# A change to a kernel

A Trainium2 kernel in raw Bass. Each change is traced through the code before it is run; then its result is given, and at the end why.

## The inputs

From the reference program:

~~~python
D_MODEL = 1024
BATCH = 1
SEQ = 512
DEPTH = 2
GRID_W = 64
CTX_LEN = 256
N_BRANCH = 4
BRANCH_W = D_MODEL // 2
GDN_HEADS = 4
GDN_DK = BRANCH_W // GDN_HEADS
GDN_DV = BRANCH_W // GDN_HEADS
GDN_CONV = 4
GDN_CHUNK = 64
HY_W = BRANCH_W
HY_ORDER = 2
HY_CONV = 3
HY_EMB = 33
HY_BANDS = (HY_EMB - 1) // 2
HY_FH = 64
HY_DECAY_TARGET = 1e-2
HY_FAST_PCT = 0.3
HY_SLOW_PCT = 1.5
HY_MIN_DECAY = math.log(HY_DECAY_TARGET) / HY_SLOW_PCT
HY_MAX_DECAY = math.log(HY_DECAY_TARGET) / HY_FAST_PCT
GQA_HEADS = 4
GQA_KV = 2
GQA_HD = BRANCH_W // GQA_HEADS
DIFF_HEADS = 4
DIFF_HD = BRANCH_W // DIFF_HEADS
DIFF_QK = DIFF_HD // 2
Q_BLOCK = 128
ROPE_THETA = 10000.0
EPS = 1e-6
ALPHA = (2.0 * DEPTH) ** 0.25
BETA = (8.0 * DEPTH) ** -0.25
N_IN = (3 * GDN_HEADS * GDN_DK + 4 * GDN_HEADS + BRANCH_W + 4 * HY_W + 2 * GQA_HEADS * GQA_HD + 2 * GQA_KV * GQA_HD
        + 4 * DIFF_HEADS * DIFF_QK + DIFF_HEADS * DIFF_HD + BRANCH_W + N_BRANCH * D_MODEL)
F32 = jnp.float32
~~~

The reference program's inputs, by name, type and shape:

~~~text
x: float32 [1, 512, 1024]
c: float32 [1, 1024]
ctx: float32 [1, 256, 1024]
c_ctx: float32 [1024]
w_ada: float32 [2, 1024, 3072]
b_ada: float32 [2, 3072]
w_in: float32 [2, 1024, 11792]
gdn_conv: float32 [2, 4, 1536]
gdn_a_log: float32 [2, 2, 4]
gdn_dt_bias: float32 [2, 2, 4]
gdn_norm: float32 [2, 128]
hy_conv: float32 [2, 3, 1536]
hy_w1: float32 [2, 33, 64]
hy_b1: float32 [2, 64]
hy_w2: float32 [2, 64, 64]
hy_b2: float32 [2, 64]
hy_w3: float32 [2, 64, 64]
hy_b3: float32 [2, 64]
hy_w4: float32 [2, 64, 2048]
hy_freq: float32 [2, 64]
hy_bias: float32 [2, 2, 512]
gqa_qn: float32 [2, 128]
gqa_kn: float32 [2, 128]
diff_lam: float32 [2, 4, 64]
diff_norm: float32 [2, 128]
w_br: float32 [2, 4, 512, 1024]
w_out: float32 [2, 1024, 1024]
ln_g: float32 [2, 1024]
ln_b: float32 [2, 1024]
~~~

## The kernel

This version passes the check below. Parts that the changes do not touch are left out, as marked.

~~~python
import math
from contextlib import ExitStack
import numpy as np
import concourse.bass as bass
from concourse import mybir
D = 1024
LAT, CTX = 512, 256
TOK = LAT + CTX
DEPTH = 2
BW = D // 2
HEADS, HD = 4, 128
KV = 2
# ... lines 13 to 16 left out
ALPHA = (2.0 * DEPTH) ** 0.25
P = 128
KT = D // P
LT, CT = LAT // P, CTX // P
NT = LT + CT
BT = BW // P
# ... lines 23 to 28 stand in the diff
PAR_GC, PAR_HC, PAR_QN, PAR_KN, PAR_GN, PAR_DN, PAR_AL, PAR_DT, PAR_LAM, PAR_B, PAR_FR, NPAR = (
    0, 48, 84, 85, 86, 87, 88, 96, 104, 360, 363, 364)
C_ID, C_LE, C_GT, C_GE, C_LT, C_ONE, C_SWAP, C_EPS = range(8)
# ... lines 32 to 34 left out
ALU, ACT, AX = mybir.AluOpType, mybir.ActivationFunctionType, mybir.AxisListType
# ... lines 36 to 49 left out
def opening(l):
    if l == 0:
        yield "net", 0, 0
        for q in range(4):
            yield "ada", 0, q
        yield "net", 1, 0
# ... lines 56 to 59 left out
        yield "net", 2, 0
# ... lines 61 to 139 left out
    yield "put", 0, 0
# ... lines 141 to 145 left out
    yield "put", 0, 1
# ... lines 147 to 156 left out
    yield "put", 1, 0
    yield "blk", 1, 1
    yield "u", 5, 0
    yield "u", 6, 0
    yield "u", 7, 0
# ... lines 162 to 176 stand in the diff
                if h and 1 <= at < (4 if l == 0 else 3):
                    yield "nrm", at - 1, 0
# ... lines 179 to 191 stand in the diff
    s = []
    for kind, a, b in opening(l):
        if kind == "ada":
# ... lines 195 to 197 left out
    for n, b in enumerate(BRANCHES):
        gates = [("w", O_MG + D * n + P * d) for d in range(8)]
        if b == "gdn":
            s += [("w", O_GDN + P * j) for j in range(12)] + gates[:7]
        if b == "hyena":
            first = [O_HY + 1024, O_HY, O_HY + 512]
            s += [("w", first[0])]
            for o in range(2):
                s += [("w", first[o] + P * j) for j in range(1, 4)] + [gates.pop(0)]
                for kind, st, m in convolution(l):
                    if kind == "gate":
                        s += [gates.pop(0)]
                    elif kind == "next":
                        s += [("w", first[o + 1])]
                    else:
                        s += [(kind, st, m)]
            s += [("w", first[2] + P * j) for j in range(1, 4)] + gates[:1]
# ... lines 215 to 227 left out
RAW_DUE = [16 * sum(RAW_DMAS[s % RAW:s + 1:RAW]) for s in range(len(STREAM))]
INV_AT = [i for i, x in enumerate(STREAM) if x[1] == "inv"]
LAYER_AT = [sum(x[0] < l for x in STREAM) for l in range(DEPTH)]
class Lane:
    def __init__(self, eng, sems):
        self.eng, self.sems = eng, sems
        self.made, self.due, self.pieces, self.owner = {}, {}, 0, {}
    def done(self, ins, name):
        ins.then_inc(self.sems[name], 1)
        self.made[name] = self.made.get(name, 0) + 1
    def own(self, name):
        self.eng.wait_ge(self.sems[name], self.made[name])
    def step(self, ins, name):
        self.done(ins, name)
        self.own(name)
    def take(self, name, n=1):
        self.due[name] = self.due.get(name, 0) + n
        self.eng.wait_ge(self.sems[name], self.due[name])
# ... lines 246 to 254 left out
def trunk(nc, A, out):
    es = ExitStack()
    with es:
        def sb(name, shape, dt=f32, stack=es):
            return stack.enter_context(nc.sbuf_tensor("t_" + name, shape, dt))
        names = ("stream_used", "w_hi", "w_ready", "fence_pe", "fence_act", "fence_dve", "act_step", "dve_step",
                 "ada_silu", "ada_row", "ada_t", "ada_mod",
                 "f_mlp", "f_arg", "f_sin", "f_h4", "f_sd", "f_w4", "f_fo", "f_oc", "f_stage",
                 "ln_var", "ln_sd", "ln_n", "ln_x", "ln_t", "ln_u", "ln_split",
# ... lines 264 to 269 left out
                 "on_ss", "on_sd", "on_x", "on_t", "on_ok",
                 "mg_sil", "mg_y", "mg_sg", "mg_br", "mg_acc", "gl_mm", "gl_ev",
                 "hy_z1", "hy_tr", "hy_z", "hy_fo", "hy_oc", "hy_ps", "hy_h", "hy_y", "hy_inv",
# ... lines 273 to 279 stand in the diff
        raw_ld = [es.enter_context(nc.semaphore(f"raw_ld{i}")) for i in range(RAW)]
        ht_ld = [es.enter_context(nc.semaphore(f"ht_ld{i}")) for i in range(3)]
        hs_ld = [es.enter_context(nc.semaphore(f"hs_ld{i}")) for i in range(2)]
# ... lines 283 to 285 left out
        logits = nc.dram_tensor("gate_logits", (DEPTH, 4, KT, P, TOK), f32, kind="Internal").ap()
        ps = es.enter_context(nc.psum_tensor("ps", [P, 8, 512], f32))
# ... lines 288 to 292 left out
        with ExitStack() as m:
            early = sb("early", [P, KT * TOK], stack=m)
        u_hi = sb("u_hi", [P, KT, TOK], f32r)
        with ExitStack() as m:
            u_lo = sb("u_lo", [P, KT, TOK], f32r, m)
        net = sb("net", [P, KT * TOK])
        acc = sb("acc", [P, KT * TOK])
        acc_f = acc[:, :].rearrange("p (k t) -> p k t", k=KT)
        acc_t = acc[:, :].rearrange("p (i d) -> p i d", i=NT)
# ... lines 302 to 309 left out
        grow = sb("grow", [2, D])
        sel = sb("sel", [2, 2, P])
        cs = sb("cs", [P, KT, 2])
        oT = sb("oT", [P, BT, TOK])
# ... lines 314 to 320 left out
        fz = net[0:33, 0:TOK]
        farg = net[0:64, TOK:2 * TOK]
        fk = net[0:64, 2 * TOK:3 * TOK]
        fmid = net[0:64, 3 * TOK:4 * TOK]
        mlpw = net[0:64, 4 * TOK:4 * TOK + 192]
        oT_flat = oT[:, :, :].rearrange("p a b -> p (a b)")
        fact = net[0:64, 4 * TOK + 192:5 * TOK + 192]
        w4 = net[0:64, 5 * TOK + 192:5 * TOK + 192 + 2048]
        abT = oT_flat[0:16, 2048:2048 + TOK]
        m_buf = oT_flat[:, 0:2 * BW].rearrange("p (d w) -> p d w", d=2)
        g_gst = oT_flat[:, 2 * BW:4 * BW].rearrange("p (d w) -> p d w", d=2)
# ... lines 332 to 341 stand in the diff
        row0 = early[0:1, 4096:4096 + BW]
        w4d = early[0:64, 4608:5632].rearrange("p (o w) -> p o w", o=2)
        uf = oT_flat[:, 0:2 * TOK].rearrange("p (a t) -> p a t", a=2)
        with ExitStack() as m:
            qT, kT = sb("g_qT", [P, HEADS, TOK], stack=m), sb("g_kT", [P, HEADS, TOK], stack=m)
            gtok = sb("gtok", [P, NT, BW], stack=m)
            state = sb("state", [P, 2, BW], stack=m)
# ... lines 349 to 353 left out
            with ExitStack() as m2:
# ... lines 355 to 357 left out
                wab = sb("wab", [P, KT * 16], stack=m2)
                wab_hi, wab_lo = sb("wab_hi", [P, KT * 16], f32r, m2), sb("wab_lo", [P, KT * 16], f32r, m2)
            with ExitStack() as m2:
                grp = sb("grp", [P, 2, 7, BW], stack=m2)
        ktok = acc[:, 0:NT * BW].rearrange("p (i w) -> p i w", i=NT)
        vtok = acc[:, NT * BW:2 * NT * BW].rearrange("p (i w) -> p i w", i=NT)
        with ExitStack() as m:
            z = sb("z", [P, NT, BW], stack=m)
            y = sb("y", [P, 2, 4 * BW], stack=m)
            hring = sb("hring", [P, 2, 2, 2, BW], stack=m)
            hcv_all = sb("hcv", [P, 4 * BW], stack=m)
            h_odd = sb("h_odd", [P, 2, BW], stack=m)
            h_gst = sb("h_gst", [P, 2, BW], stack=m)
# ... lines 371 to 373 left out
        with ExitStack() as m:
            aq = sb("aq", [P, HEADS, TOK], stack=m)
            ak = sb("ak", [P, HEADS, TOK], stack=m)
            av = sb("av", [P, NT, BW], stack=m)
            atok = sb("atok", [P, NT, BW], stack=m)
# ... lines 379 to 386 left out
            a_gst = sb("a_gst", [P, 2, BW], stack=m)
        with ExitStack() as m:
            b_hi, b_lo = sb("b_hi", [P, BT, TOK], f32r, m), sb("b_lo", [P, BT, TOK], f32r, m)
            sil = sb("sil", [P, 2, TOK], stack=m)
# ... lines 391 to 402 stand in the diff
        def tiles(full):
            return NT if full else LT
        def streams(l):
            return ((0, 0, LT), (1, LT, CT))[:2 - l]
# ... lines 407 to 416 left out
        def filter_inputs(l):
            yield w4, A["hy_w4"][l]
            for t0, nt in ((0, LT), (LT, CT)):
# ... lines 420 to 424 left out
        def residual(l, i):
            src = A["h1"] if l else A["x"] if i < LT else A["ctx"]
            r0 = P * (i if l or i < LT else i - LT)
# ... lines 428 to 433 stand in the diff
        FENCES = 10
        HS_DONE = (6, 10)
        def groups(l):
# ... lines 437 to 452 left out
        def items(l):
            return [(h, q) for h in range(HEADS) for q in range(tiles(l == 0))]
        def keys(q):
            return (0, TOK) if q < LT else (LAT, TOK)
# ... lines 457 to 461 left out
        def gate_units(l):
            return KT * len(segs(l == 0))
        WOVEN, LAST_TILES = KT - 1, 2
# ... lines 465 to 477 left out
        def _(sp):
            at, spectra = [0], [0]
            def load(dst, src, name):
                sp.dma_start(dst, src).then_inc(sems[name], 16)
            def pieces(n):
                for _ in range(n):
                    s = at[0]
                    if s >= RAW:
                        if IS_RAW[s - RAW]:
                            sp.wait_ge(sems["stream_used"], s - RAW + 1)
                        else:
                            sp.wait_ge(sems["w_ready"], CONV_OF[s - RAW] + 1)
                    x, dst = source(STREAM[s]), raw[:, s % RAW, :]
                    if STREAM[s][1] == "fwd":
                        nt = CT if STREAM[s][2] else LT
                        x = x.rearrange("p (c t f) -> p c t f", c=2, t=nt)
                        y = dst[:, 0:2 * nt * P].rearrange("p (r c h f) -> p r c h f", r=2, c=2, h=nt // 2)
                        for half in range(2):
                            for r in range(2):
                                sp.dma_start(y[64 * half:64 * half + 64, r, :, :, :], x[r:P:2, :, half:nt:2, :])\
                                    .then_inc(raw_ld[s % RAW], 16)
                    elif STREAM[s][1] == "inv" and STREAM[s][2]:
                        sp.dma_start(dst[:, 0:2 * CTX], x).then_inc(raw_ld[s % RAW], 16)
                    else:
                        sp.dma_start(dst, x).then_inc(raw_ld[s % RAW], 16)
                    at[0] += 1
            def fenced(n):
                for w in ("pe", "act", "dve"):
                    sp.wait_ge(sems["fence_" + w], n)
            def spectrum(l, st, o, m):
                i = spectra[0]
                if i >= 2:
                    sp.wait_ge(sems["hy_h"], i - 1)
                for a in range(2):
                    sp.dma_start(hring[:, i % 2, :, a, :], A["hs"][l, st, o, 2 * m + a]).then_inc(hs_ld[i % 2], 16)
                spectra[0] += 1
            def skip_tile(l, i):
                n = (NT if l else 0) + i
                if i >= 3:
                    sp.wait_ge(sems["wo_h"], n - 2)
                sp.dma_start(htile[:, n % 3, :], residual(l, i)).then_inc(ht_ld[n % 3], 16)
# ... lines 519 to 525 stand in the diff
                for a, b in segs(l == 0):
                    u = stored[0]
                    sp.wait_ge(sems["gl_ev"], u + 1)
                    stage = (g_gst, h_gst, a_gst, a_gst)[n]
                    sp.dma_start(logits[l, n, j, :, a:b], stage[:, u % 2, 0:b - a]).then_inc(gl_st[u % 2], 16)
                    stored[0] += 1
            def gate_loads(l, n):
                for i in range(2):
                    sp.wait_ge(gl_st[i], 16 * ((stored[0] + 1 - i) // 2))
                w = TOK if l == 0 else LAT
                for d in range(KT):
                    if d < WOVEN:
                        sp.dma_start(sg[:, d, 0:w], logits[l, n, d, :, 0:w]).then_inc(sg_ld[d // 4], 16)
# ... lines 539 to 544 left out
            def open_loads(l):
                for kind, a, b in opening(l):
                    if kind == "ada" and (a, b) in ((0, 3), (1, 0), (2, 0), (3, 0), (4, 0), (5, 0)):
                        if a >= 2:
                            sp.wait_ge(sems["ada_row"], 6 * l + a - 1)
                        elif a == 0 and l:
                            sp.wait_ge(sems["wo_t"], 2 * NT)
                        sp.dma_start(bada[:, a % 2, :], A["b_ada"][l][:, a * 512:(a + 1) * 512]).then_inc(bada_ld[a % 2], 16)
# ... lines 553 to 555 left out
            for l in range(DEPTH):
# ... lines 557 to 570 left out
                for i in range(2):
                    sp.wait_ge(hs_st[i], 16 * HS_DONE[l])
# ... lines 573 to 613 left out
                load(lng[:, :, :], A["ln"][l], "ld_ln")
                if l:
                    sp.wait_ge(sems["st_h"], 16 * NT)
# ... lines 617 to 620 left out
                for i in range(3, tiles(l == 0)):
# ... lines 622 to 624 left out
            sp.wait_ge(sems["st_h"], 16 * (NT + LT))
        @block.gpsimd
        def _(pool):
            for c, s in enumerate(CONV_AT):
                pool.wait_ge(sems["w_hi"], c + 1)
                pool.tensor_tensor(wlo[:, c % CONV, :], raw[:, s % RAW, :], whi[:, c % CONV, :].bitcast(f32),
# ... lines 631 to 637 stand in the diff
        @block.tensor
        def _(pe):
            ln = Lane(pe, sems)
            at, nslot, spectra, freed, owner = [0], [0], [0], {}, {}
            def claim(*banks):
                for b in banks:
                    if b in owner:
                        name, n = owner.pop(b)
                        pe.wait_ge(sems[name], n)
            def lend(name, *banks):
                freed[name] = freed.get(name, 0) + 1
                for b in banks:
                    owner[b] = (name, freed[name])
            def piece():
                s = at[0]
                at[0] += 1
# ... lines 654 to 659 left out
            def mm3(o, lh, ll, rh, rl, first, last):
                pe.matmul(o, lh, rh, start=first, stop=False)
                pe.matmul(o, lh, rl, start=False, stop=False)
                return pe.matmul(o, ll, rh, start=False, stop=last)
            def heads(bank, lhs, rhs):
                for h in range(HEADS):
                    c = slice(h * P, (h + 1) * P)
                    last = pe.matmul(ps[:, bank, c], lhs(h, c), rhs(h, c), start=True, stop=True)
                return last
            def turn(bank, src):
                for h in range(HEADS):
                    last = pe.transpose(ps[:, bank, h * P:(h + 1) * P], src[:, h * P:(h + 1) * P], ident)
                return last
            def project(full, reader, first=False):
                i = nslot[0] % 2
                nslot[0] += 1
                claim(2 * i, 2 * i + 1)
                hi, lo = piece()
                for k in range(KT):
                    if first:
                        ln.take("ln_split")
                    for a, b in segs(full):
                        last = mm3(slot(i)[:, a:b], hi[:, k * P:(k + 1) * P], lo[:, k * P:(k + 1) * P],
                                   u_hi[:, k, a:b], u_lo[:, k, a:b], k == 0, k == KT - 1)
                ln.done(last, "stream_used")
                lend(reader, 2 * i, 2 * i + 1)
            def gate_steps(l, banks):
                x = 0
                for j in range(WOVEN):
                    hi, lo = piece()
                    for a, b in segs(l == 0):
                        bank = banks[x % len(banks)]
# ... lines 692 to 851 left out
            def gdn_scan(l):
# ... lines 853 to 880 left out
                def within_chunk(d):
                    ln.take("g_at_ok")
                    claim(6)
                    ln.done(heads(6, lambda h, c: grp[:, d, 6, c], lambda h, c: grp[:, d, 0, c]), "g_oa")
                    lend("g_o2", 6)
# ... lines 886 to 889 left out
                for t in range(NT):
                    cc = [chunk(t, d) for d in range(2)]
                    outs = [l == 0 or c < LT for c in cc]
                    for lv in range(1, LEVELS):
# ... lines 894 to 937 left out
                        if lv == 2:
                            for d in range(2):
                                if outs[d]:
                                    ln.take("g_a")
                                    claim(3 * d)
# ... lines 943 to 947 left out
                    for d in range(2):
# ... lines 949 to 951 left out
                        claim(B + 2)
# ... lines 953 to 955 left out
                    for d in range(2):
                        B, tok = 3 * d, slice(cc[d] * P, (cc[d] + 1) * P)
                        if outs[d]:
                            claim(B)
# ... lines 960 to 963 left out
                    for d in range(2):
                        ln.take("g_vn_ok")
                        if t + 1 < NT:
                            ln.take("g_ktail")
                            claim(3 * d + 2)
                            ln.done(heads(3 * d + 2, lambda h, c: ktail[:, d, c], lambda h, c: grp[:, d, 0, c]), "g_su")
                            lend("g_s", 3 * d + 2)
                    for d in range(2):
                        if outs[d] and (d == 0 or t + 1 == NT):
                            within_chunk(d)
                    yield
            def out_norm(l, tok):
# ... lines 976 to 984 stand in the diff
                ln.take("mg_y", BT)
                for p in range(4):
                    hi, lo = piece()
                    for dd in range(2):
                        i = 2 + dd
                        claim(2 * i, 2 * i + 1)
                        for k in range(BT):
                            for a, b in segs(full):
                                c0 = (dd * BT + k) * P
                                last = mm3(slot(i)[:, a:b], hi[:, c0:c0 + P], lo[:, c0:c0 + P],
                                           b_hi[:, k, a:b], b_lo[:, k, a:b], k == 0, k == BT - 1)
                        ln.done(last, "stream_used" if dd else "mg_br")
                        lend("mg_acc", 2 * i, 2 * i + 1)
            def hyena(l):
                full = l == 0
                def to_tok(o, j, conv):
# ... lines 1001 to 1004 left out
                    spread(lambda t: parity_block(hcv[:, j % 2, :], 0, LT, t) if t < LT else
                           parity_block(hcv[:, j % 2, :], LAT, CT, t - LT), tiles(full), 2, "hy_tr", "hy_z")
                gates = gate_steps(l, hyena_banks(l))
                project(full, "cv_done")
                for o in range(2):
                    for j in range(1, 4):
                        project(full, "cv_done")
# ... lines 1012 to 1016 left out
                    for kind, st, m in convolution(l):
                        t0, nt = (LT, CT) if st else (0, LT)
# ... lines 1019 to 1021 left out
                        elif kind == "next":
                            project(full, "cv_done")
# ... lines 1024 to 1057 left out
            def attend(l, diff):
# ... lines 1059 to 1092 left out
                def scores(n):
                    h, q = its[n]
                    ka, kb = keys(q)
                    for c in range(nh):
                        i = (n * nh + c) % 2
                        claim(2 * i, 2 * i + 1)
                        r = slice(64 * c, 64 * c + 64) if diff else slice(0, P)
# ... lines 1100 to 1105 left out
                def turn_probs(n):
                    nk = (keys(its[n][1])[1] - keys(its[n][1])[0]) // P
                    ln.take("at_norm")
                    claim(4, 5)
                    for t in range(nk):
                        last = pe.transpose(slot(2)[:, t * P:(t + 1) * P],
                                            prob[:, n * nh % (2 * nh), t * P:(t + 1) * P], ident)
                    ln.done(last, "at_pt")
                    lend("at_pt_ok", 4, 5)
                def weigh(n):
# ... lines 1116 to 1119 left out
                    claim(b)
# ... lines 1121 to 1130 left out
                def main():
# ... lines 1132 to 1135 left out
                    scores(0)
                    yield
                    for n in range(len(its)):
# ... lines 1139 to 1160 stand in the diff
                        h, n = a // 2, a % 2
                        if a == 0:
                            ln.take("wo_in", 2)
                        hi, lo = piece()
                        for x, i in enumerate(halves(l)[h]):
                            bank = out_bank(l, h, n, x)
                            if b == 0:
# ... lines 1168 to 1174 stand in the diff
                    if kind == "evac":
                        for x in range(len(halves(l)[a])):
                            lend("wo_t", out_bank(l, a, b, x))
            for l in range(DEPTH):
                open_layer(l)
                fence(ln, "pe")
                steps = gate_steps(l, scan_banks(l))
# ... lines 1182 to 1191 stand in the diff
                merge(l)
                fence(ln, "pe")
                attend(l, False)
                fence(ln, "pe")
# ... lines 1196 to 1205 stand in the diff
        def _(act):
            ln = Lane(act, sems)
            nslot, stage, high, units, odd, used = [0], [0], [0], [0], [0], [0]
            def split_next():
# ... lines 1210 to 1213 left out
                act.activation(whi[:, c % CONV, :], raw[:, s % RAW, :], ACT.Copy).then_inc(sems["w_hi"], 1)
# ... lines 1215 to 1228 left out
            def gate_evacs(l, banks, stage):
                x = 0
                for j in range(WOVEN):
                    for a, b in segs(l == 0):
                        bank, u = banks[x % len(banks)], units[0]
# ... lines 1234 to 1242 left out
                        ln.done(run(stage[:, u % 2, 0:b - a], ps[:, bank, 0:b - a], ACT.Copy), "gl_ev")
# ... lines 1244 to 1271 left out
            def run(o, i, f, **kw):
                return act.activation(o, i, f, **kw)
# ... lines 1274 to 1286 left out
            def open_layer(l):
                if l == 0:
# ... lines 1289 to 1291 left out
                    act.dma_start(sel[:, :, :], A["sel"]).then_inc(sems["ld_const"], 16)
# ... lines 1293 to 1295 left out
                for kind, a, b in opening(l):
                    if kind == "net":
                        sine(l, a)
                        if a == 1:
                            for i in range(NT):
                                act.dma_start(acc_t[:, i, :], residual(l, i)).then_inc(sems["ld_h"], 16)
# ... lines 1302 to 1314 left out
                    if kind == "put":
# ... lines 1316 to 1318 left out
                        for i in range(2):
                            act.dma_start(A["hs"][l, st, o, 2 * b + i],
                                          hstage[:, n % 2, i, :].rearrange("p (a b) -> p a b", a=2)).then_inc(hs_st[n % 2], 16)
# ... lines 1322 to 1326 left out
                    if kind == "stat":
                        if l:
                            ln.take("wo_out")
                            act.dma_start(A["h1"][P * a:P * a + P, :], acc_t[:, a, :]).then_inc(sems["st_h"], 16)
# ... lines 1331 to 1466 left out
            def merge(l, n):
                w = width(l == 0)
                for j in range(BT):
                    pieces_used()
                    s = next_slot()
                    if j >= 2:
                        act.wait_ge(sems["mg_y"], ln.due.get("mg_y", 0) + j - 1)
                    ln.done(run(sil[:, j % 2, 0:w], s[:, 0:w], ACT.Silu), "mg_sil")
                ln.due["mg_y"] = ln.due.get("mg_y", 0) + BT
                for d in range(WOVEN):
                    act.wait_ge(sg_ld[d // 4], (16 * (WOVEN - 4) if d // 4 else 64) * (4 * l + n + 1))
                    ln.done(run(sg[:, d, 0:w], sg[:, d, 0:w], ACT.Sigmoid), "mg_sg")
                pieces_used()
                ln.done(run(sg[:, WOVEN, 0:w], next_slot()[:, 0:w], ACT.Sigmoid), "mg_sg")
                pieces_used(4)
# ... lines 1482 to 1492 left out
            def hyena(l):
# ... lines 1494 to 1500 left out
                for o in range(2):
# ... lines 1502 to 1508 left out
                    for kind, st, m in convolution(l):
# ... lines 1510 to 1522 left out
                        else:
                            pieces_used(1, False)
                            if m == frequencies(st) - 1:
                                for j in range(4):
                                    o0 = inverse_at(st, j)
                                    ins = run(oT[:, j, t0 * P:(t0 + nt) * P].rearrange("p (s r) -> p r s", r=2),
# ... lines 1529 to 1536 left out
            def attend(l, diff):
# ... lines 1538 to 1593 left out
                def put(n):
                    nk = keys(its[n][1])[1] - keys(its[n][1])[0]
                    ln.take("at_pt")
                    if n >= 2:
                        act.wait_ge(sems["at_pv"], pv0 + n - 1)
                    ln.done(run(pT[:, n % 2, 0:nk], slot(2)[:, 0:nk], ACT.Copy), "at_pt_ok")
                pt0, pv0 = ln.due.get("at_pt", 0), ln.due.get("at_pv", 0)
                def main():
# ... lines 1602 to 1605 left out
                    exps(0)
                    yield
                    for n in range(len(its)):
# ... lines 1609 to 1616 stand in the diff
                ln.due["at_pv"] = pv0 + len(its)
# ... lines 1618 to 1633 stand in the diff
            for l in range(DEPTH):
                open_layer(l)
                fence(ln, "act")
# ... lines 1637 to 1642 left out
                merge(l, 0)
# ... lines 1644 to 1646 left out
                merge(l, 1)
# ... lines 1648 to 1650 left out
                merge(l, 2)
# ... lines 1652 to 1655 left out
                merge(l, 3)
# ... lines 1657 to 1659 left out
        def _(dve):
# ... lines 1661 to 1667 left out
            def tt(o, a, b, op):
                return dve.tensor_tensor(o, a, b, op)
# ... lines 1670 to 1673 left out
            def stt(o, a, s, b, op0, op1):
                return dve.scalar_tensor_tensor(out=o, in0=a, scalar=s, in1=b, op0=op0, op1=op1)
            def step(ins):
                ln.step(ins, "dve_step")
            def split(x, hi, lo, name):
                step(dve.tensor_copy(hi, x))
                ln.done(tt(lo, x, hi.bitcast(f32), ALU.subtract), name)
            def layer_stats(x, st, m, name):
                for a in range(2):
                    last = dve.bn_stats(st[:, a, :], x[:, a * 512:(a + 1) * 512])
                step(last)
                ln.done(dve.bn_aggr(m, st[:, :, :]), name)
            def reduced(l, at_slot):
# ... lines 1687 to 1690 left out
                step(ts(a, slot(at_slot)[0:64, 0:w], par[0:64, PAR_B + i:PAR_B + i + 1], par[0:64, PAR_FR:PAR_FR + 1],
                        ALU.add, ALU.mult))
                step(ts(k, a, 1.0 / (2 * math.pi), MAGIC, ALU.mult, ALU.add))
                step(ts(k, k, MAGIC, None, ALU.subtract))
                for c in TWO_PI_PARTS:
                    step(stt(a, k, -c, a, ALU.mult, ALU.add))
                ln.done(ts(a, a, 3.1415925, -3.1415925, ALU.min, ALU.max), "f_arg")
            def row(l, n):
                dve.wait_ge(bada_ld[n % 2], 16 * (3 * l + n // 2 + 1))
                dst = mrow[:, n % 2, :] if n < 4 else grow[:, (n - 4) * 512:(n - 3) * 512]
                ln.done(tt(dst, ps[0:2, 6 + n % 2, :], bada[:, n % 2, :], ALU.add), "ada_row")
            def modulation(n):
# ... lines 1703 to 1706 left out
                else:
                    ln.done(ts(mod[:, 4 * n:4 * n + 4, :], t, 1.0, None, ALU.add), "ada_mod")
# ... lines 1709 to 1711 left out
                ln.done(ts(nmr[:, n, i:i + 1], v[:, i, 0:1], r[:, i:i + 1], -1.0, ALU.mult, ALU.mult), "ln_n")
            def summed(l, i):
                n = (NT if l else 0) + i
# ... lines 1715 to 1720 stand in the diff
                ln.done(tt(x, x, lng[:, 0, :], ALU.mult), "wo_g")
            def sum_weights(l):
# ... lines 1723 to 1725 left out
                step(tt(w[:, :, 0, :], w[:, :, 0, :], w[:, :, 1, :], ALU.add))
                ln.done(dve.tensor_copy(w[:, :, 1, :], w4d), "f_w4")
            def open_layer(l):
                g = groups(l)
                dve.wait_ge(sems["ld_par"], 16 * (l + 1))
                def taps(x, t):
# ... lines 1732 to 1734 left out
                    ln.done(tt(y, ps[:, b0:b0 + 2, :], dec[:, t0 + t, :].unsqueeze(1).broadcast_to([P, 2, BW]), ALU.mult),
                            "f_sd")
                    if t == 0:
                        ln.own("f_sd")
                        step(tt(row0, y[0:1, 0, :], y[0:1, 1, :], ALU.add))
                        step(stt(y[0:1, 0, :], row0, 0.5, hyb[:, o * BW:(o + 1) * BW], ALU.mult, ALU.add))
                        step(ts(y[0:1, 1, :], row0, 0.5, None, ALU.mult))
                for kind, a, b in opening(l):
                    if kind == "net":
# ... lines 1744 to 1784 left out
            def conv(s, cv, full, taps, c0, signal):
                ln.take("cv_tap")
                todo = [(a, b, x) for x in range(taps) if x != 1 for a, b in segs(full)]
                for n, (a, b, x) in enumerate(todo):
                    w = par[:, c0 + x:c0 + x + 1]
                    if x == 0:
                        ins = stt(cv[:, a + 1:b], s[:, a:b - 1], w, cv[:, a + 1:b], ALU.mult, ALU.add)
                    else:
                        ins = stt(cv[:, a:b - x + 1], s[:, a + x - 1:b], w, cv[:, a:b - x + 1], ALU.mult, ALU.add)
# ... lines 1794 to 1869 left out
            def gdn_scan(l):
# ... lines 1871 to 1907 left out
                def within_chunk(t, d):
                    c = chunk(t, d)
                    if l == 0 or c < LT:
                        ln.take("g_oa")
                        ln.step(tt(gtok[:, c, :], ps[:, 6, :], gtok[:, c, :], ALU.add), "g_o2")
# ... lines 1913 to 1919 left out
                for t in range(NT):
                    cc = [chunk(t, d) for d in range(2)]
                    outs = [l == 0 or c < LT for c in cc]
                    for lv in range(1, LEVELS):
# ... lines 1924 to 1936 left out
                        if lv == 1:
                            if t:
                                within_chunk(t - 1, 1)
                            for d in range(2):
                                if outs[d]:
                                    B, c = 3 * d, cc[d]
                                    ln.take("g_qk")
                                    step(each(lambda h, s: stt(grp[:, d, 0, s], ps[:, B, s],
# ... lines 1945 to 1953 left out
                        if lv == LEVELS - 2:
                            for d in range(2):
# ... lines 1956 to 1959 left out
                                ln.done(each(lambda h, s: stt(grp[:, d, 0, s], ps[:, 3 * d + 2, s],
                                                              gsc[:, 3, i0 + h:i0 + h + 1], grp[:, d, 0, s],
                                                              ALU.mult, ALU.add)), "g_r")
# ... lines 1963 to 1969 left out
                    if t + 1 < NT:
                        for d in range(2):
                            i0 = cc[d] * 8 + d * 4
                            ln.take("g_su")
                            ln.step(each(lambda h, s: stt(state[:, d, s], state[:, d, s],
                                                          ec[:, 4, i0 + h:i0 + h + 1], ps[:, 3 * d + 2, s],
# ... lines 1976 to 1983 stand in the diff
                for i in range(nt):
                    step(tt(tmp, tok[:, i, :], tok[:, i, :], ALU.mult))
                    ins = dve.tensor_reduce(ss[:, 0, i * HEADS:(i + 1) * HEADS], by_head(tmp), AX.X, ALU.add)
                    if i == nt - 1:
                        ln.done(ins, "on_ss")
                    else:
                        step(ins)
                ln.take("on_sd")
                step(dve.reciprocal(ss[:, 1, 0:nt * HEADS], ss[:, 1, 0:nt * HEADS]))
                for i in range(nt):
# ... lines 1994 to 2000 stand in the diff
                    nslot[0] += 1
                    ln.take("mg_sil")
                    step(tt(yv[:, 0:w], oT[:, j, 0:w], sil[:, j % 2, 0:w], ALU.mult))
                    step(dve.tensor_copy(b_hi[:, j, 0:w], yv[:, 0:w]))
                    ln.step(tt(b_lo[:, j, 0:w], yv[:, 0:w], b_hi[:, j, 0:w].bitcast(f32), ALU.subtract), "mg_y")
                ln.skip(1)
                nslot[0] += 1
                for p in range(4):
                    ln.take("mg_sg", 2)
                    for dd in range(2):
                        k, s = 2 * p + dd, slot(2 + dd)
                        if dd:
                            ln.piece()
                        else:
                            ln.take("mg_br")
                        if first:
                            ln.done(tt(acc_f[:, k, 0:w], s[:, 0:w], sg[:, k, 0:w], ALU.mult), "mg_acc")
# ... lines 2018 to 2023 stand in the diff
                nt = tiles(full)
                for o in range(2):
# ... lines 2026 to 2033 left out
                    for kind, st, m in convolution(l):
# ... lines 2035 to 2041 left out
                        tt(hv[:, :, 0, :], ps[:, 0:2, :], h_odd[:, :, :], ALU.add)
# ... lines 2043 to 2050 left out
                        step(tt(hw[:, 1, :, :], hw[:, 1, :, :], vs, ALU.add))
# ... lines 2052 to 2054 left out
                        tt(yv2[:, 0, :, :], hw[:, :, 0, :], hw[:, :, 1, :], ALU.add)
# ... lines 2056 to 2064 left out
            def attend(l, diff):
# ... lines 2066 to 2130 left out
                def normalise(n):
                    h, q = its[n]
                    nk = keys(q)[1] - keys(q)[0]
                    for c in range(nh):
# ... lines 2135 to 2139 left out
                        if c:
                            step(ts(r, r, lam[:, 5:6], None, ALU.mult))
                            ln.done(stt(p0, p1, r, p0, ALU.mult, ALU.add), "at_norm")
# ... lines 2143 to 2158 left out
                        results(n - 1)
                results(len(its) - 1)
                ln.own("at_o")
# ... lines 2162 to 2171 stand in the diff
                    if kind == "net":
                        reduced(l + 1, 3)
                    if kind == "w4":
                        sum_weights(l + 1)
                    if kind == "out" and b < 3:
# ... lines 2177 to 2187 stand in the diff
                    if kind == "sum":
                        summed(l, a)
                    if kind == "nrm":
                        unit_factors(wmv, wrs, a, 0)
                    if kind == "gain":
                        gained(a)
            for l in range(DEPTH):
# ... lines 2195 to 2201 left out
                merge(l, True)
# ... lines 2203 to 2205 left out
                merge(l, False)
                fence(ln, "dve")
                attend(l, False)
                fence(ln, "dve")
                merge(l, False)
                fence(ln, "dve")
# ... lines 2212 to 2218 stand in the diff
    f = np.float32
    t = {}
    eye = np.eye(P, dtype=f)
# ... lines 2222 to 2237 left out
    sel = np.zeros((2, 2, P), f)
    sel[0, 0], sel[1, 1] = 1.0, 1.0
    t["sel"] = sel
# ... lines 2241 to 2252 left out
    deltas = np.abs(np.linspace(lo, hi, BW, dtype=f))
# ... lines 2254 to 2320 left out
~~~

## The check

Each version is built for the chip and then run in the instruction-level simulator with its race detector on. The run must end, and the outputs must be finite and agree with the reference within bounds. A version can fail by a data race, a semaphore race, a deadlock, NaN or inf, wrong values, a read of memory that it has not written, or a refusal by the build. The simulator fills memory that was never written with NaN and refuses most reads of bytes that still belong to an earlier tile. The race detector takes semaphore waits and drains, with what follows from them, as order. Queue order serves between TensorE's matmuls and transposes, except in the row-tile case below; on another engine it does not order a compute instruction's write after an earlier compute instruction's read, whatever the distance. It also counts as data races, when nothing orders them, two engines on one PSUM bank and 32-partition quadrant, reads included; two matmuls from different row tiles of one tiling mode into one bank and quadrant; and two Pool instructions in which different Q7 cores both read or both write the same 16 partitions, the cores being counted from each operand's start partition. A wait on an engine's compute instruction covers its earlier compute instructions. Most reads of SBUF or PSUM bytes last written under another tensor's name are refused, padding included.

## Change 1, to the kernel above

~~~diff
--- before.py
+++ after.py
@@ -23,6 +23,7 @@
 RAW, CONV = 3, 3
 LEVELS = 7
 IN_DVE = 4
+EARLY = 3
 O_GDN, O_AB, O_GG, O_HY, O_HG = 0, 1536, 1552, 2064, 3600
 O_GQ, O_GK, O_GV, O_GQG = 4112, 4624, 4880, 5136
 O_DQ, O_DK, O_DV, O_DG, O_MG = 5648, 6160, 6672, 7184, 7696
@@ -162,15 +163,17 @@
     yield "put", 1, 1
 def projecting(l):
     if l == 0:
-        yield "net", 0, 0
+        nets = {0: 0, 3: 1, 5: 2}
     for h in range(2):
         for n in range(2):
             for q in range(4):
                 yield "out", 2 * h + n, q
                 at = 4 * n + q
-                if l == 0 and h == 0 and at in (2, 5):
-                    yield "net", 1 + at // 5, 0
-                if l == 0 and h == 0 and at == 7:
+                if h == 0 and at == 0:
+                    yield "gb", 0, 0
+                if l == 0 and h == 0 and at in nets:
+                    yield "net", nets[at], 0
+                if l == 0 and h == 0 and at == 1:
                     yield "w4", 0, 0
                 if h and at < (3 if l == 0 else 2):
                     yield "sum", at, 0
@@ -179,13 +182,19 @@
                 if h and 2 <= at < (5 if l == 0 else 4):
                     yield "gain", at - 2, 0
             yield "evac", h, n
+            if l and h and n == 0:
+                yield "part", 2, 0
+                yield "part", 3, 0
     if l:
-        yield "sum", 2, 0
-        yield "sum", 3, 0
+        yield "end", 2, 1
+        yield "part", 2, 1
+        yield "end", 3, 1
         yield "nrm", 2, 0
+        yield "part", 3, 1
         yield "nrm", 3, 0
         yield "gain", 2, 0
         yield "gain", 3, 0
+        yield "add", 3, 0
 def halves(l):
     return ((0, 1, 2), (3, 4, 5)) if l == 0 else ((0, 1), (2, 3))
 def stream_of(l):
@@ -273,7 +282,7 @@
                  "at_xw", "at_sq", "at_sw", "at_sum", "at_rs", "at_qk", "at_vc", "at_vt", "at_vtok",
                  "at_ssq", "at_ssd", "at_sc",
                  "at_s", "at_max", "at_exp", "at_norm", "at_pt", "at_pt_ok", "at_pv", "at_o",
-                 "wo_in", "wo_gb", "wo_gb_ok", "wo_t", "wo_h", "wo_x", "wo_g", "wo_out",
+                 "wo_in", "wo_gb", "wo_gb_ok", "wo_t", "wo_h", "wo_x", "wo_g", "wo_out", "wo_end",
                  "ld_c", "ld_const", "ld_mlp", "ld_filter", "ld_par", "ld_h", "ld_ab", "ld_tab", "ld_ln", "st_h")
         sems = {n: es.enter_context(nc.semaphore(n)) for n in names}
         bada_ld = [es.enter_context(nc.semaphore(f"bada_ld{i}")) for i in range(2)]
@@ -332,10 +341,10 @@
         ktail = oT_flat[:, 4 * BW:6 * BW].rearrange("p (d w) -> p d w", d=2)
         with ExitStack() as m:
             sd = sb("sd", [P, 2, 2, 4, BW], stack=m)
-            hstage = sb("hstage", [P, 2, 2, 1024], stack=m)
+            sd_ctx = sb("sd_ctx", [P, 2, 2, 2, BW], stack=m)
             mrow = sb("mrow", [2, 2, 512], stack=m)
             bada = sb("bada", [2, 2, 512], stack=m)
-            sd_ctx = sb("sd_ctx", [P, 2, 2, 2, BW], stack=m)
+            hstage = sb("hstage", [P, 2, 2, 1024], stack=m)
             craw = sb("craw", [P, KT, 2], stack=m)
         dec = early[:, 0:NT * BW].rearrange("p (i w) -> p i w", i=NT)
         hyb = early[0:1, 3072:4096]
@@ -391,12 +400,17 @@
             yv = sb("yv", [P, TOK], stack=m)
             sg = sb("sg", [P, KT, TOK], stack=m)
         with ExitStack() as m:
-            m_hi, m_lo = sb("m_hi", [P, KT, TOK], f32r, m), sb("m_lo", [P, KT, TOK], f32r, m)
-            gb = sb("gb", [P, 2, D], stack=m)
-            lng = sb("lng", [P, 2, D], stack=m)
+            mb_hi = sb("mb_hi", [P, KT - EARLY, TOK], f32r, m)
+            mb_lo = sb("mb_lo", [P, KT - EARLY, TOK], f32r, m)
             wst = sb("wst", [P, NT, 2, 6], stack=m)
             wmv = sb("wmv", [P, NT, 2], stack=m)
             wrs = sb("wrs", [P, NT], stack=m)
+            sb("pad_wrs", [P, 512 - 15 * NT], stack=m)
+            gb = sb("gb", [P, 2, D], stack=m)
+            lng = sb("lng", [P, 2, D], stack=m)
+            sb("pad_lng", [P, 2304], stack=m)
+            ma_hi = sb("ma_hi", [P, EARLY, TOK], f32r, m)
+            ma_lo = sb("ma_lo", [P, EARLY, TOK], f32r, m)
         htile = oT[:, :, :].rearrange("p a b -> p (a b)").rearrange("p (i d) -> p i d", i=3)
         def segs(full):
             return ((0, LAT), (LAT, TOK)) if full else ((0, LAT),)
@@ -428,6 +442,10 @@
             return src[r0:r0 + P, :]
         def out_bank(l, h, n, x):
             return 3 * n + x if l == 0 else 4 * h + 2 * n + x
+        def mixed(k, w):
+            if k < EARLY:
+                return ma_hi[:, k, w], ma_lo[:, k, w]
+            return mb_hi[:, k - EARLY, w], mb_lo[:, k - EARLY, w]
         def taps_of(l, x):
             st, _, _, o = groups(l)[x]
             return (sd_ctx if st else sd)[:, o, :, :, :]
@@ -519,7 +537,10 @@
             def outputs(l):
                 for i in range(tiles(l == 0)):
                     dst = A["h1"] if l == 0 else out
-                    sp.wait_ge(sems["wo_out"], (NT if l else 0) + i + 1)
+                    if l and i == LT - 1:
+                        sp.wait_ge(sems["wo_end"], 1)
+                    else:
+                        sp.wait_ge(sems["wo_out"], (NT if l else 0) + i + 1)
                     sp.dma_start(dst[P * i:P * i + P, :], acc_t[:, i, :]).then_inc(sems["st_h"], 16)
             stored = [0]
             def gate_stores(l, n, j):
@@ -631,7 +652,7 @@
                                    ALU.subtract).then_inc(sems["w_ready"], 1)
                 l = STREAM[s][0]
                 if s + 1 == len(STREAM) or STREAM[s + 1][0] != l:
-                    for i in range(tiles(l == 0)):
+                    for i in range(NT if l == 0 else LT - 1):
                         pool.wait_ge(sems["wo_g"], (NT if l else 0) + i + 1)
                         pool.tensor_tensor(acc_t[:, i, :], acc_t[:, i, :], lng[:, 1, :], ALU.add)\
                             .then_inc(sems["wo_out"], 1)
@@ -976,9 +997,9 @@
                 ln.take("on_x", tiles(l == 0))
                 for h in range(HEADS):
                     spread(lambda t: tok[:, t, h * P:(h + 1) * P], tiles(l == 0), 2 + h % 2, "on_t", "on_ok")
-            def merge(l, begun=0):
+            def merge(l):
                 full = l == 0
-                for j in range(begun, BT):
+                for j in range(BT):
                     project(full, "mg_sil")
                 freed["mg_sg"] = freed.get("mg_sg", 0) + WOVEN
                 project(full, "mg_sg")
@@ -1139,22 +1160,23 @@
                         if n + 1 < len(its):
                             scores(n + 1)
                         yield
+                        turn_probs(n)
+                        yield
                         if n:
                             weigh(n - 1)
-                        yield
-                        turn_probs(n)
                         yield
                     weigh(len(its) - 1)
                 between(l, main(), gate_steps(l, (7,)), 3 * len(its) + 2, WOVEN - (LAST_TILES if diff else 0))
             def project_out(l):
                 full = l == 0
-                for r in range(2 if full else 1):
-                    for n in range(2):
-                        claim(6 + n)
-                        ln.done(pe.matmul(ps[:, 6 + n, :], sel[:, r, :], grow[:, n * 512:(n + 1) * 512],
-                                          start=True, stop=True), "wo_gb")
-                        lend("wo_gb_ok", 6 + n)
                 for kind, a, b in projecting(l):
+                    if kind == "gb":
+                        for r in range(2 if full else 1):
+                            for n in range(2):
+                                claim(6 + n)
+                                ln.done(pe.matmul(ps[:, 6 + n, :], sel[:, r, :], grow[:, n * 512:(n + 1) * 512],
+                                                  start=True, stop=True), "wo_gb")
+                                lend("wo_gb_ok", 6 + n)
                     if kind == "net":
                         network(l + 1, a, 3)
                     if kind == "out":
@@ -1168,7 +1190,7 @@
                                 claim(bank)
                             for kk in range(2):
                                 k = 2 * b + kk
-                                last = mm3(ps[:, bank, :], m_hi[:, k, i * P:(i + 1) * P], m_lo[:, k, i * P:(i + 1) * P],
+                                last = mm3(ps[:, bank, :], *mixed(k, slice(i * P, (i + 1) * P)),
                                            hi[:, kk * 512:(kk + 1) * 512], lo[:, kk * 512:(kk + 1) * 512],
                                            k == 0, k == KT - 1)
                         ln.done(last, "stream_used")
@@ -1182,10 +1204,9 @@
                 gdn_project(l, steps)
                 fence(ln, "pe")
                 weave(l, gdn_scan(l), steps, SCAN_PHASES, WOVEN - LAST_TILES - 1)
-                project(l == 0, "mg_sil")
                 out_norm(l, gtok)
                 fence(ln, "pe")
-                merge(l, 1)
+                merge(l)
                 fence(ln, "pe")
                 hyena(l)
                 fence(ln, "pe")
@@ -1196,10 +1217,9 @@
                 merge(l)
                 fence(ln, "pe")
                 attend(l, True)
-                project(l == 0, "mg_sil")
                 out_norm(l, atok)
                 fence(ln, "pe")
-                merge(l, 1)
+                merge(l)
                 fence(ln, "pe")
                 project_out(l)
         @block.scalar
@@ -1609,8 +1629,8 @@
                         if n + 1 < len(its):
                             exps(n + 1)
                         yield
+                        put(n)
                         yield
-                        put(n)
                         yield
                 evacs = gate_evacs(l, (7,), a_gst)
                 between(l, main(), evacs, 3 * len(its) + 2, WOVEN - (LAST_TILES if diff else 0))
@@ -1618,16 +1638,17 @@
                 return evacs
             def project_out(l):
                 full = l == 0
-                for r in range(2 if full else 1):
-                    for n in range(2):
-                        ln.take("wo_gb")
-                        ln.done(run(gb[:, r, n * 512:(n + 1) * 512], ps[:, 6 + n, :], ACT.Copy), "wo_gb_ok")
                 for kind, a, b in projecting(l):
+                    if kind == "gb":
+                        for r in range(2 if full else 1):
+                            for n in range(2):
+                                ln.take("wo_gb")
+                                ln.done(run(gb[:, r, n * 512:(n + 1) * 512], ps[:, 6 + n, :], ACT.Copy), "wo_gb_ok")
                     if kind == "net":
                         sine(l + 1, a)
                     if kind == "out":
                         pieces_used()
-                    if kind == "sum":
+                    if kind == "sum" or (kind == "part" and b):
                         deviation(wmv[:, a, 1:2], wrs[:, a:a + 1])
                     if kind == "nrm":
                         normed(a, wrs, 0, "wo_x")
@@ -1715,6 +1736,18 @@
                 dve.wait_ge(ht_ld[n % 3], 16 * (n // 3 + 1))
                 ln.step(stt(acc_t[:, i, :], htile[:, n % 3, :], ALPHA, acc_t[:, i, :], ALU.mult, ALU.add), "wo_h")
                 layer_stats(acc_t[:, i, :], wst[:, i, :, :], wmv[:, i, :], "ln_var")
+            def evacuated(l, i, b, h, x):
+                c = slice(b * 512, (b + 1) * 512)
+                ln.done(tt(acc_t[:, i, c], ps[:, out_bank(l, h, b, x), :], gb[:, 0 if i < LT else 1, c], ALU.mult), "wo_t")
+            def part_summed(l, i, b):
+                c = slice(b * 512, (b + 1) * 512)
+                n = NT + i
+                dve.wait_ge(ht_ld[n % 3], 16 * (n // 3 + 1))
+                ln.own("wo_t")
+                step(stt(acc_t[:, i, c], htile[:, n % 3, c], ALPHA, acc_t[:, i, c], ALU.mult, ALU.add))
+                step(dve.bn_stats(wst[:, i, b, :], acc_t[:, i, c]))
+                if b:
+                    ln.done(dve.bn_aggr(wmv[:, i, :], wst[:, i, :, :]), "ln_var")
             def gained(i):
                 ln.take("wo_x")
                 x = acc_t[:, i, :]
@@ -1976,8 +2009,8 @@
                                                           ALU.mult, ALU.add)), "g_s")
                     for d in range(2):
                         between_chunks(t, d)
-                        if d == 0 or t + 1 == NT:
-                            within_chunk(t, d)
+                    for d in range(2 if t + 1 == NT else 1):
+                        within_chunk(t, d)
                 ln.skip(WOVEN)
             def out_norm(l, tok, ss, tmp):
                 nt = tiles(l == 0)
@@ -1994,7 +2027,7 @@
                     x = by_head(tok[:, i, :])
                     r = ss[:, 1, i * HEADS:(i + 1) * HEADS].unsqueeze(2).broadcast_to([P, HEADS, P])
                     ln.done(tt(x, x, r, ALU.mult), "on_x")
-            def merge(l, first):
+            def merge(l, first, last=False):
                 w = width(l == 0)
                 for j in range(BT):
                     ln.skip(1)
@@ -2018,6 +2051,8 @@
                         else:
                             step(tt(yv[:, 0:w], s[:, 0:w], sg[:, k, 0:w], ALU.mult))
                             ln.step(tt(acc_f[:, k, 0:w], acc_f[:, k, 0:w], yv[:, 0:w], ALU.add), "mg_acc")
+                            if last and k < EARLY:
+                                split(acc_f[:, k, 0:w], *mixed(k, slice(0, w)), "wo_in")
             def hyena(l):
                 full = l == 0
                 w = width(full)
@@ -2162,10 +2197,9 @@
             def project_out(l):
                 full = l == 0
                 w = width(full)
-                for k in range(KT):
-                    split(acc_f[:, k, 0:w], m_hi[:, k, 0:w], m_lo[:, k, 0:w], "wo_in")
+                for k in range(EARLY, KT):
+                    split(acc_f[:, k, 0:w], *mixed(k, slice(0, w)), "wo_in")
                 ln.own("wo_in")
-                ln.take("wo_gb_ok", 4 if full else 2)
                 if l + 1 < DEPTH:
                     dve.wait_ge(sems["ld_par"], 16 * (l + 2))
                 for kind, a, b in projecting(l):
@@ -2177,11 +2211,18 @@
                         ln.skip(1)
                     if kind == "out" and b == 3:
                         ln.piece()
-                    if kind == "evac":
+                    if kind == "end":
+                        evacuated(l, a, b, 1, a - 2)
+                    if kind == "part":
+                        part_summed(l, a, b)
+                    if kind == "add":
+                        ln.own("wo_g")
+                        ln.done(tt(acc_t[:, a, :], acc_t[:, a, :], lng[:, 1, :], ALU.add), "wo_end")
+                    if kind == "evac" and not (l and a and b):
+                        if a == 0 and b == 0:
+                            ln.take("wo_gb_ok", 4 if full else 2)
                         for x, i in enumerate(halves(l)[a]):
-                            ins = tt(acc_t[:, i, b * 512:(b + 1) * 512], ps[:, out_bank(l, a, b, x), :],
-                                     gb[:, 0 if i < LT else 1, b * 512:(b + 1) * 512], ALU.mult)
-                            ln.done(ins, "wo_t")
+                            evacuated(l, i, b, a, x)
                         if b:
                             ln.own("wo_t")
                             dve.wait_ge(sems["ld_ln"], 16 * (l + 1))
@@ -2212,7 +2253,7 @@
                 attend(l, True)
                 out_norm(l, atok, ass, prob[:, 0, 0:BW])
                 fence(ln, "dve")
-                merge(l, False)
+                merge(l, False, True)
                 fence(ln, "dve")
                 project_out(l)
 def shape_tables():
~~~

### Trace

1. Hunks in order.
- `EARLY = 3` is new. `projecting` moves the nets to at 0, 3, 5 and `w4` to at 1, and yields `gb`, `part`, `end` and `add`.
- Semaphore `wo_end` is new. `hstage` and `sd_ctx` swap places. The mix buffers split into `mb_*` (5 tiles) and `ma_*` (3 tiles) with pads, and `gb` and `lng` move.
- `mixed` is new. SP waits `wo_end` for the last tile. Pool adds only 3 tiles in layer 1.
- The early `project` before `out_norm` goes, and `merge` does all four.
- `attend` swaps `turn_probs` and `weigh` on PE and moves `put` on ACT.
- The `gb` matmuls and copies move behind the first `out`.
- DVE gets `evacuated`, `part_summed`, `add`, a later `within_chunk`, and splits inside the last merge.

2. Does `ma_*` touch live merge data? In floats from the scope base: `b_hi`, `b_lo` 0..6144, `sil` to 7680, `yv` to 8448, `sg` to 14592. New scope: `mb_hi`, `mb_lo` 0..7680, statistics 90 (72+12+6), pad to 8192, `gb` to 10240, `lng` to 12288, pad 2304 to 14592, `ma_hi` to 16896, `ma_lo` to 19200. `ma_hi` starts exactly at the end of `sg`, and allocator rounding could only push it later. The scope grows by about 2.7K floats; the gdn scope prints 17408 plus unseen tensors, so no full total can be formed.

3. Could the early `ma_*` write meet a DMA still reading `a_gst`? SP waits `gl_st` in full before the `sg` loads, ACT waits `sg_ld` before `mg_sg`, and DVE takes `mg_sg` before its write. The attention tensors end at the fence. This is ordered.

4. Split values and counts. `acc_f[:, k]` is complete after `ln.step(..., "mg_acc")`, then k = 0, 1, 2 are split; `range(3, 8)` follows. That is 8 `wo_in` per layer, against 4 takes of 2 on PE. `ln.own("wo_in")` stands before `acc_t` is overwritten. `mixed` indexes k-3 = 0..4 in five tiles, and the star arguments land on `lh, ll` and on `hi, lo`.

5. `gb` delay. Layer 0 output banks are 3n+x, 0..5, so 6 and 7 serve `gb` and the networks through `claim`. In layer 1 banks 6 and 7 are claimed at h=1, n=1, after `wo_gb_ok`. PE, ACT and DVE follow one generator. DVE takes 4 or 2 `wo_gb_ok` at the first `evac`, after PE and ACT have passed `gb`. No cycle appears. `w4` at at=1 uses `w4` and `w4d`, disjoint from `fact` (3264..4032). Its SP load position is left out.

6. Layer 1 tail. Evacuations are (0,0), (0,1), (1,0), then `end` 2 and `end` 3: `out_bank(1,1,1,a-2)` gives banks 6, 7, after the last `ln.piece()`. `part` 2,0 uses n=8, `ht_ld[2]` at 48. `part` 3,0 uses n=9, `ht_ld[0]` at 64; SP's load needs `wo_h` 7, which is six from layer 0 plus `summed(1, 0)`, done at at=0 of h=1. DVE reaches that point without the later pieces, so there is no deadlock here.

7. Does the statistics handshake match? ACT does deviation 2, normed 2, deviation 3, normed 3. DVE does part 2, nrm 2, part 3, nrm 3. Each `bn_stats` is stepped before `bn_aggr`, and both halves of `wst` are filled. `wo_g` reaches 10: Pool waits 7, 8, 9, DVE owns 10, adds and raises `wo_end` to 1, and SP stores tile 3. Both loops close.

8. `attend`. Could `turn_probs(n)` before `weigh(n - 1)` lock? It needs `at_norm` of n and the release of banks 4, 5 by `put(n-1)`, already issued. `put(n)` needs `at_pv` at pv0+n-1, which is weigh(n-2) from the previous trip. At n=2 that is weigh(0), issued in trip 1. DVE ends a trip with `results(n - 1)`; whether `normalise(n)` stands before it is left out, though `results` closing the trip fits that. `exps(n + 1)` overwrites a `prob` slot read by turn_probs(n-1), which ACT has waited on in `put(n-1)`. Last trip: `weigh(len(its) - 1)` still follows its put.

9. Scan. DVE now runs both `between_chunks` and then `within_chunk(t, 0)`. PE issues all state products before within_chunk, so nothing printed that `between_chunks` takes comes later. At t=NT-1 both sides do d=0 then 1, and bank 6 passes by `g_o2`. Removing the early `project` keeps the slot and piece order; its piece is merely used after the fence, and the ACT and DVE sides already counted it in `merge`.

10. Opening of layer 1 over the tail of layer 0, without a fence. `sd` 0..8192 covers `mb_*` and the statistics. DVE's sd write follows later PE products, and `gained` took every `wo_x`, so ACT's statistics reads are covered. `mrow` and `bada` at 12288..14336 lie in the pad. `hstage` at 14336..18432 covers most of `ma_*`, in this tail read only by PE, and ACT fills it after later PE results. `lng`, which Pool still reads, lies under `sd_ctx` only, and `streams(1)` has the latent stream alone. The swap keeps `hstage` off `lng`.

11. `hstage` after the opening: its last DMA (`put` 1,1) reads 16384..18432 or 14336..16384 while the gdn tensors come next. Before, those bytes lay under `gtok`, `state` and the tensors after; now they lie under later ones such as `grp` or the projection scratch. Who waits `hs_st` before those are written? The printed wait is SP's: `sp.wait_ge(hs_st[i], 16 * HS_DONE[l])`. Whether the first gdn scratch write follows an SP load behind that wait is left out, as are 349-357 and 1322-1326. This stays the weakest place.

12. Weighing: counts, banks, offsets and the rewritten tail all agree. The riskiest new access with printed lines is the `ma_hi` write during the last merge, closed by its start at 14592 and by the `gl_st`, `sg_ld`, `mg_sg` chain. The unresolved one is the moved `hstage`, which would show as a data race. A pass is the forecast.

Verdict before the run: it passes the check (chance of passing: 66 in 100).

### Result

The version failed with a data race.

~~~text
RaceCondition: Single-core race (core 0)
WRITE(t_mrow) without proper synchronization with prior op READ(t_lng) which is Pool instruction #132, but this WRITE is only synchronized with Pool instructions through #129.
Prior Instruction I-1416 :  PL TensorTensor wait:S[wo_g]>=3 out=[dt.float32@t_acc_set+2048:[[6144, 128], [1, 1024]]] in=[dt.float32@t_acc_set+2048:[[6144, 128], [1, 1024]], dt.float32@t_lng_set+1024:[[2048, 128], [1, 1024]]] op=AluOpType.add  update:S[wo_out]++1
Current Instruction I-24131 : DVE TensorTensor wait:S[bada_ld0]>=64 out=[dt.float32@t_mrow_set:[[1024, 2], [1, 512]]] in=[dt.float32@ps_set+3072:[[4096, 2], [1, 512]], dt.float32@t_bada_set:[[1024, 2], [1, 512]]] op=AluOpType.add  update:S[ada_row]++1
~~~

## Trying a fix

DVE's first `mrow` write in layer 1 (`bada_ld0` at 64, so n = 0) meets Pool's add for tile 2 of layer 0 (`wo_g` >= 3), which still reads `lng[:, 1, :]`. The two tensors share bytes, although unrounded sums end `lng` at 12288, exactly where `mrow` starts. The pads count raw floats. Rounded to 32 bytes, the likely allocation unit, `wst`, `wmv`, `wrs` and `pad_wrs` take 288 + 64 + 32 + 1696 = 2080 bytes, 520 floats instead of 512. `lng` then ends at 12296, eight floats inside `mrow`. The line `sb("pad_wrs", [P, 512 - 15 * NT], stack=m)` set this off. A repair here can leave rounding room below `gb`, while `ma_hi` stays beyond `sg`. Moving 32 floats from `pad_wrs` to `pad_lng` supplies both and needs no extra wait.

~~~diff
--- before.py
+++ after.py
@@ -406,8 +406,8 @@
             wmv = sb("wmv", [P, NT, 2], stack=m)
             wrs = sb("wrs", [P, NT], stack=m)
-            sb("pad_wrs", [P, 512 - 15 * NT], stack=m)
+            sb("pad_wrs", [P, 480 - 15 * NT], stack=m)
             gb = sb("gb", [P, 2, D], stack=m)
             lng = sb("lng", [P, 2, D], stack=m)
-            sb("pad_lng", [P, 2304], stack=m)
+            sb("pad_lng", [P, 2336], stack=m)
             ma_hi = sb("ma_hi", [P, EARLY, TOK], f32r, m)
             ma_lo = sb("ma_lo", [P, EARLY, TOK], f32r, m)
~~~

With 32-byte rounding `gb` starts at 8168 and `lng` covers 10216 to 12264, clear of `mrow` and `sd`. `ma_hi` stays at 14600, past `sg`, and the scope total is unchanged. `gb` now overlaps the last 24 floats of `sd`, but its readers are DVE evacuations covered by `ln.own("wo_t")`. The remaining risk is a hidden fault, above all the moved `hstage` against the next gdn tensors, whose waits are partly left out. A pass is more likely than not. Chance of passing: 77 in 100.

The patched version passed the check.

The patched version passed, though it was not run on a chip. The pass bears out that the spill of `lng` into `mrow` was the fault, but it does not measure the rounding unit, which the try called likely. The patch cures the fault by parting the bytes and adds no wait. By the same likely rounding it gives up the parting of `sd` from `gb`, which now share 24 floats. The check reported no other fault in the patched version.

## Why change 1 failed

Shared bytes need an order between two of their users, wherever one of the two is a write, by the check and by the Trainium skill's "Trainium Architecture — The Big Picture". Before the change `mrow` and `bada` lay over `gb`, read by DVE itself, and `lng` lay under `sd_ctx`, unused in layer 1. A chip could be harmed too: an early `mrow` write would alter the last norm-offset values of partitions 0 and 1. That was not run.

The trace in hindsight. Step 10 went wrong: "`lng`, which Pool still reads, lies under `sd_ctx` only". So did its statement that `mrow` and `bada` "lie in the pad", since the start of `mrow` lies under the end of `lng`. It took the unrounded end from step 2, "statistics 90 (72+12+6), pad to 8192", whose "`lng` to 12288" was already too low. Step 2 named allocator rounding, but applied it only to `ma_hi`, where a later start does no harm. Small tensors of odd sizes stood before a border with zero slack, and that should have kept the question open.

Step 10 had already noted that no fence separates layer 0's tail from layer 1's opening, so a spill would have needed some other wait to order it. The `bada` load behind DVE's wait follows `wo_t`, DVE's own evacuation count, and no printed wait there covers Pool's `wo_out`. Step 12 then carried the error on when it said that the offsets agree.

Step 11's doubt about `hstage` is not borne out: the patched version keeps the same placement and passed the check.

To carry over. When a change packs tensors so that one ends exactly where another scope's tensor begins, add up the sizes with the allocator's rounding of each small tensor and pad. If the border has no slack, look for an order between the last use of the tensor on one side and the first later use of the tensor on the other, wherever one of the two is a write.
